# A change to a kernel

A Trainium2 kernel in raw Bass. Each change is traced through the code before it is run; then its result is given, and at the end why.

## The inputs

From the reference program:

~~~python
D_MODEL = 1024
BATCH = 1
SEQ = 256
DEPTH = 1
HEAD_DIM = 128
H_DELTA = D_MODEL // HEAD_DIM
DK_DELTA = HEAD_DIM
DV_DELTA = HEAD_DIM
CONV_WIDTH = 4
CHUNK = 64
H_DIFF = D_MODEL // HEAD_DIM
DH_DIFF = HEAD_DIM // 2
DV_DIFF = HEAD_DIM
Q_BLOCK = 128
N_BUCKETS = 32
MAX_DISTANCE = 128
N_EXPERTS = 32
TOP_K = 4
D_FF = D_MODEL
SWIGLU_LIMIT = 7.0
SWIGLU_ALPHA = 1.702
EXPERT_BLOCK = 256
EPS = 1e-6
W_DELTA_QK = H_DELTA * DK_DELTA
W_DELTA_V = H_DELTA * DV_DELTA
W_DIFF_QK = H_DIFF * 2 * DH_DIFF
W_DIFF_V = H_DIFF * DV_DIFF
CONV_CH = 2 * W_DELTA_QK + W_DELTA_V
IN_SPLITS = (W_DELTA_QK, W_DELTA_QK, W_DELTA_V, W_DELTA_V, H_DELTA, H_DELTA,
             W_DIFF_QK, W_DIFF_QK, W_DIFF_V, D_MODEL, D_MODEL)
D_IN = sum(IN_SPLITS)
kernel_name = 'hybrid_gdn_diffattn_moe_block'
_drawn_inputs = setup_inputs
def setup_inputs(seed: int = 0) -> dict:
    key = jax.random.key(seed)
    ks = jax.random.split(key, 24)
    def nrm(k, shape, scale):
        return scale * jax.random.normal(k, shape, jnp.float32)
    dt = jnp.exp(jax.random.uniform(ks[5], (DEPTH, H_DELTA), jnp.float32, math.log(1e-3), math.log(1e-1)))
    return {
        'x': nrm(ks[0], (BATCH, SEQ, D_MODEL), 1.0),
        'g_mix': 1.0 + nrm(ks[1], (DEPTH, D_MODEL), 0.02),
        'w_in': nrm(ks[2], (DEPTH, D_MODEL, D_IN), D_MODEL ** -0.5),
        'b_gate': nrm(ks[3], (DEPTH, 2, D_MODEL), 0.1),
        'conv_w': nrm(ks[4], (DEPTH, CONV_WIDTH, CONV_CH), CONV_WIDTH ** -0.5),
        'a_log': jnp.log(jax.random.uniform(ks[6], (DEPTH, H_DELTA), jnp.float32, 1.0, 16.0)),
        'dt_bias': dt + jnp.log(-jnp.expm1(-dt)),
        'g_delta_out': 1.0 + nrm(ks[7], (DEPTH, DV_DELTA), 0.02),
        'q_norm': 1.0 + nrm(ks[8], (DEPTH, DH_DIFF), 0.02),
        'k_norm': 1.0 + nrm(ks[9], (DEPTH, DH_DIFF), 0.02),
        'lambda_q1': nrm(ks[10], (DEPTH, DH_DIFF), 0.1),
        'lambda_k1': nrm(ks[11], (DEPTH, DH_DIFF), 0.1),
        'lambda_q2': nrm(ks[12], (DEPTH, DH_DIFF), 0.1),
        'lambda_k2': nrm(ks[13], (DEPTH, DH_DIFF), 0.1),
        'g_subln': 1.0 + nrm(ks[14], (DEPTH, DV_DIFF), 0.02),
        'rel_bias': nrm(ks[15], (N_BUCKETS, H_DIFF), 0.5),
        'w_o': nrm(ks[16], (DEPTH, D_MODEL, D_MODEL), D_MODEL ** -0.5),
        'g_ffn': 1.0 + nrm(ks[17], (DEPTH, D_MODEL), 0.02),
        'w_router': nrm(ks[18], (DEPTH, D_MODEL, N_EXPERTS), D_MODEL ** -0.5),
        'b_router': nrm(ks[19], (DEPTH, N_EXPERTS), 0.01),
        'w_up': nrm(ks[20], (DEPTH, N_EXPERTS, D_MODEL, 2 * D_FF), D_MODEL ** -0.5),
        'b_up': nrm(ks[21], (DEPTH, N_EXPERTS, 2 * D_FF), 0.02),
        'w_down': nrm(ks[22], (DEPTH, N_EXPERTS, D_FF, D_MODEL), D_FF ** -0.5),
        'b_down': nrm(ks[23], (DEPTH, N_EXPERTS, D_MODEL), 0.02),
    }
def setup_inputs(seed=0):
    import zlib
    import numpy as np
    out = dict(_drawn_inputs(seed))
    spreads = {}
    factors = {'lambda_q1': 5.385, 'b_up': 5.65, 'b_down': 6.483, 'g_delta_out': 3.145}
    for name, (base, spread) in spreads.items():
        noise = np.random.default_rng([zlib.crc32(name.encode()), seed]).standard_normal(out[name].shape)
        drawn = base * np.exp(spread * noise) if base else spread * noise
        out[name] = __import__('jax').numpy.asarray(drawn.astype(out[name].dtype))
    for name, factor in factors.items():
        out[name] = (out[name] * factor).astype(out[name].dtype)
    return out
~~~

## The kernel

This version passes the check below. Parts that the changes do not touch are left out, as marked.

~~~python
import math
from contextlib import ExitStack
import concourse.bass as bass
import numpy as np
from concourse import mybir
F32 = mybir.dt.float32
BF16 = mybir.dt.bfloat16
I32 = mybir.dt.int32
U32 = mybir.dt.uint32
ALU = mybir.AluOpType
ACT = mybir.ActivationFunctionType
AX_X = mybir.AxisListType.X
P = 128
EPS = 1e-6
LAM_INIT = 0.8 - 0.6 * math.exp(-0.3 * 0)
# ... lines 16 to 18 left out
TOP_K = 4
SLOTS = 64
# ... lines 21 to 28 left out
def block_kernel(nc, x, g_mix, w_in, b_gate, conv_w, a_log, dt_bias, g_delta_out, q_norm, k_norm,
                 lambda_q1, lambda_k1, lambda_q2, lambda_k2, g_subln, rel_bias, w_o, g_ffn,
                 w_router, b_router, w_up, b_up, w_down, b_down, out):
    _, T, D = x.shape
    NB = T // P
    KC = D // P
    H = D // P
    E = w_router.shape[2]
# ... lines 37 to 42 left out
    GROUPS = [C_K, C_Q, C_V, C_QD, C_KD, C_VD, C_Z, C_GA, C_GB]
    NPIECE = 2 * len(GROUPS)
    QD, KD, VD, Z, GA, GB = range(6)
    def w_place(n):
# ... lines 47 to 52 stand in the diff
    for g in (QD, KD, VD, Z, GA):
        items_b += [(g, b, n) for n in range(2) for b in range(NB)]
    items_b += [(GB, b, n) for b in range(NB) for n in range(2)]
    no_b = {it: i for i, it in enumerate(items_b)}
    after = {}
    def put(i, *its):
        after.setdefault(i, []).extend(its)
# ... lines 60 to 76 left out
    put(21, ("y3", 1))
    put(22, ("yt", 1))
    put(23, ("o0",))
    put(24, ("qs",))
    put(25, ("o1",))
# ... lines 82 to 92 stand in the diff
             21: [("kq", 1, 0)], 22: [("kq", 1, 1)]}
    for t in range(24):
# ... lines 95 to 101 left out
    USES_A = {"kq", "kt", "vt", "n2", "y1", "y2", "y3", "yt", "s1", "o0", "ks", "qs", "o1"}
    nA = {it: i for i, it in enumerate([it for it in sched if it[0] in USES_A])}
# ... lines 104 to 106 left out
    with ctx:
# ... lines 108 to 110 left out
        def sem(name):
            return ctx.enter_context(nc.semaphore(name))
        ring = sb("ring", [P, NSLOT, 4 * D])
        xt = sb("xt", [P, NB, D])
# ... lines 115 to 119 left out
        ident, tri, negm, gdor, gsubr = (consts[:, i, :] for i in range(5))
        bup3 = sb("bup3", [99, 2 * D], BF16)
# ... lines 122 to 124 left out
        ones_b = sb("ones_b", [P, P], BF16)
        iota_s = sb("iota_s", [P, P])
        iota_e = sb("iota_e", [P, E])
        seleye = sb("seleye", [96, 160], BF16)
        selE = sb("selE", [96, SLOTS], BF16)
        ones = sb("ones", [P, 1])
        par = sb("par", [P, 112])
        wba = sb("wba", [P, KC, 2 * H])
        sm = sb("sm", [P, 600])
        nr_i = sb("nr_i", [1, 2], I32)
# ... lines 135 to 139 left out
        T0 = heads_of(ring[:, 2, 0:2 * D])
        S0 = heads_of(ring[:, 2, 2 * D:])
        Mt = heads_of(ring[:, 3, 0:2 * D])
# ... lines 143 to 153 left out
        acc = ring[:, 5, 768:1536].rearrange("p (i t) -> p i t", i=3)
        sg = ring[:, 5, 1536:2304].rearrange("p (i t) -> p i t", i=3)
        sqb = ring[:, 5, 2304:3328].rearrange("p (i t) -> p i t", i=4)
        atq = ring[:, 5, 0:2 * D].rearrange("p (h t) -> p h t", h=H)
        atk = ring[:, 5, 2 * D:].rearrange("p (h t) -> p h t", h=H)
# ... lines 159 to 162 left out
        Tc_f = ring[0:64, 6, D:2 * D]
        tmp32 = ring[0:64, 6, 2 * D:3 * D]
        lgt = [ring[:, 6, 768 * i:768 * (i + 1)].rearrange("p (m k) -> p m k", m=2) for i in range(2)]
        aw = [ring[:, 6, 1536 + 384 * i:1536 + 384 * (i + 1)] for i in range(2)]
        aT = [ring[:, 6, 2304 + 384 * i:2304 + 384 * (i + 1)].rearrange("p (k q) -> p k q", k=3) for i in range(2)]
        tmpg = [ring[:, 6, 3 * D + 512 * i:3 * D + 512 * (i + 1)] for i in range(2)]
# ... lines 169 to 171 left out
        OD = xn
# ... lines 173 to 175 left out
        OD_h = heads_of(buf_a[:, :])
        gz = buf_c[:, :].rearrange("p (b d) -> p b d", b=NB)
# ... lines 178 to 180 left out
        pb = ctx.enter_context(nc.psum_tensor("pb", [P, 8, 512], F32))
# ... lines 182 to 187 left out
        m_dram = nc.dram_tensor("m_blocks", [64, 1024], F32)
        t_dram = nc.dram_tensor("t_blocks", [64, 1024], F32)
# ... lines 190 to 215 left out
        selg = moe2[:, 1792:2048].rearrange("p (b s) -> p b s", b=2)
        sel = moe3[:, 0:128].rearrange("p (b s) -> p b s", b=2)
        posm = moe3[:, 128:448].rearrange("p (b c) -> p b c", b=2)
        gate4 = moe3[:, 448:768].rearrange("p (b c) -> p b c", b=2)
        oh4 = moe3[:, 768:1024].rearrange("p (b j e) -> p b j e", b=2, j=4)
        lg = moe3[:, 1024:1088].rearrange("p (b e) -> p b e", b=2)
        gat = moe3[:, 1088:1152].rearrange("p (b e) -> p b e", b=2)
# ... lines 223 to 225 left out
        wtop = moe3[:, 1200:1208].rearrange("p (b e) -> p b e", b=2)
        s4, t4 = moe3[:, 1208:1210], moe3[:, 1210:1212]
        chob = moe3[:, 1216:1248].bitcast(BF16).rearrange("p (b e) -> p b e", b=2)
        x1T = hT
        xgt = hT[:, 0:2, :].rearrange("p c t -> p (c t)")
        idx_u = idx8.bitcast(U32)
        s_x = [sem(f"x_loaded_{b}") for b in range(NB)]
        s_par, s_small, s_lamld, s_rbld, s_wba = sem("params_loaded"), sem("small_loaded"), sem("lambdas_loaded"), sem("rel_bias_loaded"), sem("wba_loaded")
        s_rows = sem("gain_rows_loaded")
        s_piece = [sem(f"w_piece_loaded_{i}") for i in range(3)]
        s_used = sem("w_pieces_used")
        s_pool, s_dve, s_act = sem("pool_chain"), sem("dve_chain"), sem("act_chain")
        s_ident, s_const = sem("identity_built"), sem("constants_built")
        s_bupld, s_bup, s_bgst = sem("b_up_loaded"), sem("b_up_split"), sem("gate_bias_terms_placed")
        s_t5st, s_t5 = sem("t5_rows_stored"), sem("t5_bias_loaded")
# ... lines 241 to 247 stand in the diff
        s_kdd, s_kda, s_dif, s_dex = sem("kdec_difference"), sem("kdec_ready"), sem("decay_difference"), sem("decay_ready")
        s_psA, s_psAf = sem("psA_steps_done"), sem("psA_steps_taken")
        s_psB, s_psBf = sem("psB_steps_done"), sem("psB_steps_taken")
        s_mst, s_m32, s_tc, s_tst, s_t0 = sem("m_stored"), sem("m_blocks_loaded"), sem("inverse_blocks_ready"), sem("inverse_stored"), sem("inverse_loaded")
        s_tc0 = sem("inverse_blocks_started")
        s_t0z, s_off, s_s0 = sem("t0_zeroed"), sem("m_diagonal_cleared"), sem("s0_ready")
# ... lines 254 to 256 left out
        s_lam = sem("lambda_ready")
        s_lg, s_nm, s_ex = sem("logits_done"), sem("row_max_ready"), sem("exp_done")
# ... lines 259 to 265 stand in the diff
        s_cs, s_plan, s_gtt = sem("positions_summed"), sem("route_plan_ready"), sem("gates_transposed")
        s_ml, s_bdn, s_wrt = sem("moe_params_loaded"), sem("b_down_loaded"), sem("router_scaled")
        s_xtr1, s_x1T, s_xTl, s_zero, s_gpad = sem("x1_transposed"), sem("x1T_ready"), sem("last_x1T_ready"), sem("moe_tiles_zeroed"), sem("padded_gates_ready")
        s_sst = sem("x1_half_squares")
        s_slab = [sem(f"slab_loaded_{i}") for i in range(NSLOT)]
        s_sused = sem("slabs_used")
        s_sel, s_sele, s_selg = sem("token_selection_ready"), sem("bias_selection_ready"), sem("gate_selection_ready")
        s_gath, s_xgt, s_xtr = sem("tokens_gathered"), sem("gathered_rows_taken"), sem("gathered_transposed")
# ... lines 274 to 280 left out
        def w_piece(n):
            if n < NPIECE:
                c = GROUPS[n // 2] + 512 * (n % 2)
                return win[:, c:c + 512].rearrange("(k p) n -> p k n", p=P)
            return w_o[0][:, 512 * (n - NPIECE):512 * (n - NPIECE) + 512].rearrange("(k p) n -> p k n", p=P)
        def piece_at(n):
            return ring[:, w_place(n), :].rearrange("p (k n) -> p k n", n=512)
# ... lines 288 to 294 left out
        def _(sp):
# ... lines 296 to 300 left out
            def consumed(r, s):
                e, j = s // 6, s % 6
                if j == 3:
                    sp.wait_ge(s_up, r * E + e + 1)
                elif j == 5:
                    sp.wait_ge(s_dn, r * E + e + 1)
                else:
# ... lines 308 to 339 stand in the diff
                elif RING[i] == 6:
                    sp.wait_ge(s_gm, 24 - 4 * 3)
                elif RING[i] == 3:
                    sp.wait_ge(s_oar, 1)
# ... lines 344 to 350 stand in the diff
                consumed(0, s - NSLOT)
                load(s)
            sp.wait_ge(s_plan, 1)
            nr = sp.value_load(nr_i[0:1, 0:1], min_val=1, max_val=T // SLOTS)
            with sp.If(nr > 1):
# ... lines 356 to 367 left out
        def _(pool):
            n = [0]
            def link(ins):
                n[0] += 1
                ins.then_inc(s_pool, 1)
                pool.wait_ge(s_pool, n[0])
# ... lines 374 to 401 left out
            pool.dma_start(r_dram.ap(), rowbuf[:, None, 0:384].to_broadcast([8, P, 384])).then_inc(s_t5st, 16)
            pool.wait_ge(s_bupld, 16 * 4)
            for i in range(3):
                link(pool.tensor_copy(bup_t, bup_f))
                pool.dma_start(bup3[96 + i:97 + i, :], bup_t[96:97, :]).then_inc(s_bgst, 16)
                link(pool.tensor_copy(bup3[32 * i:32 * i + 32, :], bup_t[32 * i:32 * i + 32, :]))
                if i < 2:
                    pool.wait_ge(s_bgst, 16 * (i + 1))
# ... lines 410 to 416 stand in the diff
            link(ins)
            pool.sem_inc(s_t0z, 1)
            pool.dma_start(gffn_pairs.rearrange("p (j c) -> p j c", c=2), g_ffn[0].rearrange("(j p c) -> p j c", p=P, c=2)).then_inc(s_ml, 16)
            pool.dma_start(wrt[:, :, :], w_router[0].rearrange("(c p) e -> p c e", p=P)).then_inc(s_ml, 16)
            pool.dma_start(brow[:, :], b_router[0:1, :].to_broadcast([P, E])).then_inc(s_ml, 16)
# ... lines 422 to 424 left out
            pool.dma_start(bias5, bass.AP(r_dram, P - 1, [[383, P], [384 * P, H], [1, T]])).then_inc(s_t5, 16)
            link(pool.memset(Tc_f, 0.0))
            pool.memset(ring[0:64, 6, D:2 * D:33], 1.0).then_inc(s_tc0, 1)
# ... lines 428 to 434 left out
            for i, src in enumerate((qdt, kdt)):
                if i:
                    pool.wait_ge(s_red, 1)
                for j in range(4):
                    pool.wait_ge(s_pjf, 24 + 4 * i + j + 1)
                    _, b, n_ = items_b[4 * i + j]
# ... lines 441 to 453 left out
        def _(act_e):
            sc = nc.scalar
            n = [0]
            def link(ins):
                n[0] += 1
                ins.then_inc(s_act, 1)
                act_e.wait_ge(s_act, n[0])
# ... lines 461 to 469 left out
            def root(name, y, w):
                act_e.wait_ge(s_var, ROOTS.index(name) + 1)
                sc.activation(y, w, ACT.Sqrt).then_inc(s_root, 1)
# ... lines 473 to 475 left out
            act_e.dma_start(dtb, dt_bias[0:1, :].to_broadcast([P, H])).then_inc(s_small, 16)
            act_e.dma_start(alog, a_log[0:1, :].to_broadcast([P, H])).then_inc(s_small, 16)
            for i, src in enumerate((lambda_q1, lambda_k1, lambda_q2, lambda_k2)):
                act_e.dma_start(lamrow[:, i, :], src[0:1, :].to_broadcast([P, 64])).then_inc(s_lamld, 16)
            def tok2(ap):
# ... lines 481 to 491 stand in the diff
                    act_e.wait_ge(s_nmm, t - 3)
                sc.activation(tok2(sqb[:, t % 4, :]), silu_out(t), ACT.Square).then_inc(s_sq, 1)
# ... lines 494 to 499 stand in the diff
                    act_e.wait_ge(s_pj, t + 1)
                    if t >= 3:
# ... lines 502 to 512 stand in the diff
                    sc.activation(alog, alog, ACT.Exp)
                    sc.activation(t1, pb[:, 6, 384:416].rearrange("p (b n) -> p b n", b=2)[:, :, 0:H], ACT.Exp, scale=-1.0).then_inc(s_bact, 1)
                    act_e.wait_ge(s_bdve, 1)
                    link(sc.activation(t2, t2, ACT.Exp, scale=-1.0))
                    sc.activation(t2, t2, ACT.Ln, bias=1.0).then_inc(s_bact, 1)
                    act_e.wait_ge(s_lam, 1)
                    sc.activation(lamv[:, 0:2], lamv[:, 0:2], ACT.Exp).then_inc(s_lam, 1)
                elif it[0] == "gc":
                    act_e.wait_ge(s_gc, 1)
                    sc.activation(egc, gc, ACT.Exp).then_inc(s_bact, 1)
# ... lines 523 to 547 left out
                elif it[0] == "qt":
                    b = it[1]
                    act_e.wait_ge(s_psB, nB[it] + 1)
                    sc.copy(atq[:, :, b * P:(b + 1) * P], psB).then_inc(s_psBf, 1)
                elif it[0] == "pj" and it[2] == 1:
                    q = it[1]
                    g, b, n_ = items_b[q]
# ... lines 555 to 560 stand in the diff
                        act_e.wait_ge(s_psAf, nA[("vt", 1)] + 1)
                        sc.copy(vd[:, b, cols], src).then_inc(s_pjf, 1)
                    else:
                        i = q - no_b[(Z, 0, 0)]
# ... lines 565 to 576 stand in the diff
                    l = lgt[h % 2]
                    e_, nm_ = es[:, h % 2], nmx[:, h % 2]
                    for i in range(2):
# ... lines 580 to 599 stand in the diff
            for b in range(NB):
                for n_ in range(2):
                    mix_taken(b, n_)
            def half_squares(b, n_):
                act_e.wait_ge(s_x1, 2 * b + n_ + 1)
                sc.activation(moe2[:, 512 * n_:512 * n_ + 512], xt[:, b, 512 * n_:512 * n_ + 512], ACT.Square, accum_out=ssp[:, b, n_:n_ + 1]).then_inc(s_sst, 1)
            def take_turned(b, n_):
                act_e.wait_ge(s_xtr1, 2 * b + n_ + 1)
                sc.copy(x1T[:, 4 * n_:4 * n_ + 4, b * P:(b + 1) * P], pb[:, n_, :].rearrange("p (c t) -> p c t", c=4)).then_inc(s_x1T, 1)
# ... lines 609 to 617 left out
            for b in range(NB):
                act_e.wait_ge(s_top, b + 1)
                sc.activation(wtop[:, b, :], top8[:, b, 0:TOP_K], ACT.Exp, bias=t4[:, b:b + 1], accum_out=s4[:, b:b + 1]).then_inc(s_tex, 1)
            def take_rows(k):
# ... lines 622 to 629 stand in the diff
            nr = act_e.value_load(nr_i[0:1, 0:1], min_val=1, max_val=T // SLOTS)
            with act_e.Fori(0, nr) as r:
                with act_e.Fori(0, E) as e:
                    k = r * E + e
                    act_e.wait_ge(s_glu, k + 2)
                    sc.activation(sgm, glu, ACT.Sigmoid, scale=ALPHA).then_inc(s_sgm, 1)
                    act_e.wait_ge(s_gtr, k + 1)
                    act_e.wait_ge(s_comb, k + 1)
                    sc.copy(GT, pb[:, 2, 0:T]).then_inc(s_GT, 1)
# ... lines 639 to 645 left out
        def _(dve):
            v = nc.vector
            n = [0]
            def link(ins):
                n[0] += 1
                ins.then_inc(s_dve, 1)
                dve.wait_ge(s_dve, n[0])
            def roots(name, y, x_, w):
                v.reciprocal(w, x_).then_inc(s_var, 1)
# ... lines 655 to 657 left out
                link(v.tensor_scalar(w, w, -0.5, 1.5, ALU.mult, ALU.add))
                link(v.tensor_tensor(y, y, w, ALU.mult))
            dve.wait_ge(s_ss, NB)
            link(v.tensor_scalar(ss, ss, 1.0 / D, EPS, ALU.mult, ALU.add))
            roots("x", rr, ss, rt2)
# ... lines 663 to 669 stand in the diff
            link(v.scalar_tensor_tensor(out=qkn_c, in0=qkn_c, scalar=math.sqrt(64), in1=kn_c, op0=ALU.mult, op1=ALU.mult))
            for i in range(4):
                b, c0 = i // 2, 4 * (i % 2)
                dve.wait_ge(s_tr, i + 1)
                v.tensor_tensor(hT[:, c0:c0 + 4, b * P:(b + 1) * P], pb[:, 2 + i, :].rearrange("p (c t) -> p c t", c=4),
                                gmix_c[:, c0:c0 + 4, None].to_broadcast([P, 4, P]), ALU.mult).then_inc(s_hT, 1)
            def silu_out(t):
                return vT[:, t - 16, :].rearrange("p (b j) -> p b j", b=2) if t >= 16 else kqT[:, t % 8, :, t // 8, :]
            def tok2(ap):
                return ap.rearrange("p (b j) -> p b j", b=2)
            def conv(t):
                dve.wait_ge(s_pjf, t + 1)
                if t >= 3:
                    dve.wait_ge(s_silu, t - 2)
                a, src = acc[:, t % 3, :], raw[:, t % 3, :]
                tap = t ^ 8 if t < 16 else t
                link(v.tensor_scalar(a, src, conv_c[:, 3, tap:tap + 1], None, ALU.mult))
                for d in (1, 2, 3):
                    ins = v.scalar_tensor_tensor(out=a[:, d:], in0=src[:, 0:T - d], scalar=conv_c[:, 3 - d, tap:tap + 1], in1=a[:, d:], op0=ALU.mult, op1=ALU.add)
                    if d < 3:
                        link(ins)
                ins.then_inc(s_conv, 1)
# ... lines 692 to 698 stand in the diff
                for h in range(H):
                    ins = v.tensor_scalar(dst[:, h], psA[:, h], col[:, h:h + 1], None, ALU.mult)
                ins.then_inc(s_psAf, 1)
            for it in sched:
# ... lines 703 to 749 left out
                elif it[0] == "kq":
                    _, b, hf = it
# ... lines 752 to 835 left out
                elif it[0] == "oan":
                    dve.wait_ge(s_gm, 8)
# ... lines 838 to 841 left out
                elif it[0] == "pj" and it[2] == 1 and it[1] >= no_b[(Z, 0, 0)]:
# ... lines 843 to 845 left out
                    cols = slice(512 * n_, 512 * n_ + 512)
                    dve.wait_ge(s_pjf, 24 + q + 1)
# ... lines 848 to 858 stand in the diff
                    if h == 0:
# ... lines 860 to 862 left out
                    for m in range(2):
                        v.scalar_tensor_tensor(out=l[:, m, 0:T], in0=pb[:, 4 + m, 0:T], scalar=rqv[:, 1, h, m:m + 1], in1=bias5[:, h, :], op0=ALU.mult, op1=ALU.add)
                        ins = v.scalar_tensor_tensor(out=l[:, m, T:T + P], in0=pb[:, 4 + m, T:T + P], scalar=rqv[:, 0, h, m:m + 1], in1=bias5[:, h, P:T], op0=ALU.mult, op1=ALU.add)
                    link(ins)
# ... lines 867 to 873 stand in the diff
                    link(v.reciprocal(r_, es[:, h % 2]))
                    if h >= 2:
                        dve.wait_ge(s_atr, h - 1)
                    link(v.tensor_scalar(r_[:, 1:4:2], r_[:, 1:4:2], lamc[:, 0:1], None, ALU.mult))
                    for j, (lo, hi) in enumerate(((0, T), (T, T + P))):
# ... lines 879 to 897 left out
            def choose(b):
                dve.wait_ge(s_lr, b + 1)
                link(v.scalar_tensor_tensor(out=lg[:, b, :], in0=pb[:, 6 + b, 0:E], scalar=rr[:, b:b + 1], in1=brow[:, :], op0=ALU.mult, op1=ALU.add))
                link(v.max(top8[:, b, :], lg[:, b, :]))
                link(v.max_index(idx_u[:, b, :], top8[:, b, :], lg[:, b, :]))
                link(v.tensor_copy(idxf[:, b, :], idx_u[:, b, :]))
# ... lines 904 to 916 stand in the diff
            v.tensor_tensor(wrt[:, :, :], wrt[:, :, :], gffn_c[:, :, None].to_broadcast([P, KC, E]), ALU.mult).then_inc(s_wrt, 1)
# ... lines 918 to 923 left out
            v.tensor_copy(x1T[:, 4:8, P:T], pb[:, 1, :].rearrange("p (c t) -> p c t", c=4)).then_inc(s_xTl, 1)
            inverse_rms(1)
            choose(1)
            def select(col):
                for b in range(NB):
                    ins = v.tensor_scalar(sel[:, b, :], iota_s[:, 0:SLOTS], posm[:, b, col], rr[:, b:b + 1], ALU.is_equal, ALU.mult)
                ins.then_inc(s_sel, 1)
            dve.wait_ge(s_cs, 1)
# ... lines 932 to 959 stand in the diff
                if r:
                    v.tensor_scalar(posm[:, :, r * E:(r + 1) * E], posm[:, :, 0:E], float(-SLOTS * r), None, ALU.add)
                ins = v.tensor_copy(gate4[:, :, r * E:(r + 1) * E], gat)
            link(ins)
            nr = dve.value_load(nr_i[0:1, 0:1], min_val=1, max_val=T // SLOTS)
            with dve.Fori(0, nr) as r:
                with dve.Fori(0, E) as e:
                    k = r * E + e
                    dve.wait_ge(s_gath, k + 1)
# ... lines 969 to 990 left out
        def _(pe):
            mm = nc.tensor.matmul
# ... lines 993 to 1011 left out
            for it in sched:
# ... lines 1013 to 1072 left out
                elif it[0] == "kq":
                    _, b, hf = it
# ... lines 1075 to 1119 left out
                elif it[0] in ("qt", "ktd"):
# ... lines 1121 to 1123 left out
                    if it[0] == "qt":
                        pe.wait_ge(s_pjf, 24 + 4)
                    else:
                        pe.wait_ge(s_kds, b + 1)
                    src = qdt if it[0] == "qt" else kdt
                    for h in range(H):
                        ins = nc.tensor.transpose(psB[:, h], src[:, b, h * P:(h + 1) * P], ident)
                    ins.then_inc(s_psB, 1)
                elif it[0] == "a1":
                    h = it[1]
                    if h == 0:
# ... lines 1135 to 1144 stand in the diff
                    pe.wait_ge(s_aw, h + 1)
                    if h >= 1:
                        pe.wait_ge(s_aT, h)
                    for k in range(3):
                        ins = nc.tensor.transpose(pb[:, 6, k * P:(k + 1) * P], aw[h % 2][:, k * P:(k + 1) * P], ident)
                    ins.then_inc(s_atr, 1)
                elif it[0] == "a3":
                    h = it[1]
                    pe.wait_ge(s_aT, h + 1)
# ... lines 1154 to 1162 left out
            def mix_turn(b, n_):
# ... lines 1164 to 1166 left out
                else:
                    pe.wait_ge(s_ode, H)
# ... lines 1169 to 1171 left out
            def w_o_half(b, n_):
                if b == 0:
                    pe.wait_ge(s_piece[(NPIECE + n_) % 3], piece_count(NPIECE + n_))
# ... lines 1175 to 1180 stand in the diff
                pe.wait_ge(s_x1, 2 * b + n_ + 1)
                if b:
                    pe.wait_ge(s_x1T, n_ + 1)
                for c in range(4):
                    ins = nc.tensor.transpose(pb[:, n_, c * P:(c + 1) * P], xt[:, b, 512 * n_ + c * P:512 * n_ + (c + 1) * P], ident)
                ins.then_inc(s_xtr1, 1)
            def route(b, n_):
                if b and n_:
                    pe.wait_ge(s_xTl, 1)
                else:
                    pe.wait_ge(s_x1T, 2 * b + n_ + 1)
                for c in range(4 * n_, 4 * n_ + 4):
# ... lines 1193 to 1198 stand in the diff
            mix_turn(1, 0)
            w_o_half(0, 1)
# ... lines 1201 to 1205 left out
            pe.sem_inc(s_used, 1)
            turn(0, 1)
            pe.wait_ge(s_wrt, 1)
# ... lines 1209 to 1226 stand in the diff
            zero_r = ys[32:64, 0:256].bitcast(BF16)
            def open_sums(b):
                for n_ in range(2):
                    mm(pb[:, 4 + 2 * b + n_, :], zero_l, zero_r, start=True, stop=True, skip_group_check=True)
            def gather():
                for b in range(NB):
                    for n_ in range(2):
                        ins = mm(pb[64 * n_:64 * n_ + 64, 3, :], sel[:, b, :], xt[:, b, 512 * n_:512 * n_ + 512], start=(b == 0), stop=(b == NB - 1), skip_group_check=True)
                ins.then_inc(s_gath, 1)
            def turn_rows():
                for j in range(4):
                    ins = nc.tensor.transpose(pb[:, 3, j * P:(j + 1) * P], xgt[:, 2 * P * (j // 2) + j % 2:2 * P * (j // 2) + 2 * P:2], ident)
                ins.then_inc(s_xtr, 1)
            def combine():
                for b in range(NB):
                    for n_ in range(2):
# ... lines 1243 to 1258 stand in the diff
                    k = r * E + e
                    pe.wait_ge(s_sele, k + 1)
# ... lines 1261 to 1265 left out
                    for c in range(KC):
# ... lines 1267 to 1269 left out
                        for n_ in range(2):
                            for hf in range(2):
                                at_ = 2 * D * (c % 2) + (2 * hf + n_) * 512
# ... lines 1273 to 1293 left out
                    for c in range(KC):
# ... lines 1295 to 1300 left out
                        for hf in range(2):
                            at_ = j * 1024 + hf * 512
# ... lines 1303 to 1325 left out
~~~

## The check

Each version is built for the chip and then run in the instruction-level simulator with its race detector on. The run must end, and the outputs must be finite and agree with the reference within bounds. A version can fail by a data race, a semaphore race, a deadlock, NaN or inf, wrong values, a read of memory that it has not written, or a refusal by the build. The simulator fills memory that was never written with NaN and refuses most reads of bytes that still belong to an earlier tile.

## Change 1, to the kernel above

~~~diff
--- before.py
+++ after.py
@@ -47,6 +47,8 @@
         return 7 + n % 3
     RING = [0, 1, 2, 3, 4, 5, 6, 9, 7, 8]
     NSLOT = len(RING)
+    EARLY = {14: (0,), 15: (1,), 16: (2,), 17: (3, 4, 5)}
+    NEARLY = 6
     SLABS = 6 * E
     per_slot = [(SLABS - i + NSLOT - 1) // NSLOT for i in range(NSLOT)]
     items_b = []
@@ -82,11 +84,12 @@
     put(28, ("osum",))
     for h in range(H):
         put(20 + 2 * h, ("a1", h))
-        put(22 + 2 * h, ("a2", h))
-        put(23 + 2 * h, ("a3", h))
+        put(22 + 2 * h, ("aw", h))
+        put(23 + 2 * h, ("a2", h))
+        put(24 + 2 * h, ("a3", h))
     for i in after:
-        after[i].sort(key=lambda it: {"a2": 0, "a1": 2}.get(it[0], 1))
-    put(38, ("odn",))
+        after[i].sort(key=lambda it: {"aw": 0, "a2": 0, "a1": 2}.get(it[0], 1))
+    put(39, ("odn",))
     put(40, ("oan",))
     sched = []
     extra = {2: [("ba",)], 4: [("gc",)], 5: [("gr",)], 8: [("E",)], 12: [("nr", 0)], 19: [("kq", 0, 0)], 20: [("kq", 0, 1)],
@@ -241,7 +244,7 @@
         s_ss, s_xn, s_tr, s_hT = sem("row_squares"), sem("rows_normalised"), sem("transposes_done"), sem("hT_blocks_ready")
         s_ptr, s_parc = sem("params_transposed"), sem("params_ready")
         s_pj, s_pjf = sem("projections_done"), sem("projections_taken")
-        s_conv, s_sig, s_silu = sem("conv_done"), sem("conv_sigmoid_done"), sem("silu_done")
+        s_conv, s_sig, s_silu = sem("conv_done"), sem("conv_tanh_done"), sem("silu_done")
         s_sq, s_nmm = sem("norm_squares_ready"), sem("norm_sums_done")
         s_bap, s_bact, s_bdve = sem("beta_a_projected"), sem("beta_a_act_steps"), sem("beta_a_dve_steps")
         s_ug, s_gcp, s_gc, s_grow = sem("g_ready"), sem("gc_summed"), sem("gc_ready"), sem("gc_rows_turned")
@@ -259,7 +262,7 @@
         s_aw, s_atr, s_aT = sem("attn_weights_ready"), sem("attn_transposed"), sem("attnT_ready")
         s_od, s_ode = sem("attn_output_done"), sem("attn_output_taken")
         s_oap, s_oar = sem("oa_squared"), sem("oa_reduced")
-        s_gs, s_gm, s_gd = sem("gate_sigmoid_done"), sem("gate_product_done"), sem("gain_product_done")
+        s_gs, s_gm, s_gd = sem("gate_tanh_done"), sem("gate_product_done"), sem("gain_product_done")
         s_mix, s_mtr, s_mixT = sem("mix_ready"), sem("mix_transposed"), sem("mixT_ready")
         s_wo, s_x1 = sem("w_o_product_done"), sem("x1_ready")
         s_lr, s_top, s_tex, s_cho = sem("router_logits_done"), sem("top_values_ready"), sem("top_exp_done"), sem("choice_ready")
@@ -308,32 +311,8 @@
                     sp.wait_ge(s_sused, r * (4 * E) + 4 * e + (1, 2, 3, 0, 4)[j])
             def load(s):
                 sp.dma_start(slot(s), slab(s)).then_inc(s_slab[s % NSLOT], 16)
-            for b in range(NB):
-                sp.dma_start(xt[:, b, :], x[0, b * P:(b + 1) * P, :]).then_inc(s_x[b], 16)
-            for n in range(NPIECE + 2):
-                if n >= 3:
-                    sp.wait_ge(s_used, n - 2)
-                if n == 8:
-                    sp.wait_ge(s_psAf, nA[("kq", 1, 1)] + 1)
-                    for b in range(NB):
-                        for d in range(4):
-                            q = 32 * b + 8 * d
-                            sp.dma_start(bass.AP(m_dram, q * 1024, [[32, 32], [1024, 8], [1, 32]]), Mt[32 * d:32 * d + 32, b, :, 32 * d:32 * d + 32]).then_inc(s_mst, 16)
-                    sp.wait_ge(s_mst, 16 * 8)
-                    sp.wait_ge(s_bup, 1)
-                    sp.dma_start(ring[0:64, 6, 0:D], m_dram.ap()).then_inc(s_m32, 16)
-                sp.dma_start(piece_at(n), w_piece(n)).then_inc(s_piece[n % 3], 16)
-                if n == 10:
-                    sp.wait_ge(s_tc, 1)
-                    sp.dma_start(t_dram.ap(), Tc_f).then_inc(s_tst, 16)
-                    sp.wait_ge(s_tst, 16)
-                    sp.wait_ge(s_t0z, 1)
-                    for b in range(NB):
-                        for d in range(4):
-                            q = 32 * b + 8 * d
-                            sp.dma_start(T0[32 * d:32 * d + 32, b, :, 32 * d:32 * d + 32], bass.AP(t_dram, q * 1024, [[32, 32], [1024, 8], [1, 32]])).then_inc(s_t0, 16)
             def front_dead(i):
-                if RING[i] == 0:
+                if RING[i] <= 2:
                     sp.wait_ge(s_psAf, nA[("o1",)] + 1)
                 elif RING[i] in (4, 5):
                     sp.wait_ge(s_ode, H)
@@ -344,7 +323,34 @@
                     sp.wait_ge(s_ode, H)
                 elif RING[i] >= 7:
                     sp.wait_ge(s_used, {9: 18, 7: 19, 8: 20}[RING[i]])
-            for s in range(NSLOT):
+            for b in range(NB):
+                sp.dma_start(xt[:, b, :], x[0, b * P:(b + 1) * P, :]).then_inc(s_x[b], 16)
+            for n in range(NPIECE + 2):
+                if n >= 3:
+                    sp.wait_ge(s_used, n - 2)
+                if n == 8:
+                    sp.wait_ge(s_psAf, nA[("kq", 1, 1)] + 1)
+                    for b in range(NB):
+                        for d in range(4):
+                            q = 32 * b + 8 * d
+                            sp.dma_start(bass.AP(m_dram, q * 1024, [[32, 32], [1024, 8], [1, 32]]), Mt[32 * d:32 * d + 32, b, :, 32 * d:32 * d + 32]).then_inc(s_mst, 16)
+                    sp.wait_ge(s_mst, 16 * 8)
+                    sp.wait_ge(s_bup, 1)
+                    sp.dma_start(ring[0:64, 6, 0:D], m_dram.ap()).then_inc(s_m32, 16)
+                sp.dma_start(piece_at(n), w_piece(n)).then_inc(s_piece[n % 3], 16)
+                for s in EARLY.get(n, ()):
+                    front_dead(s)
+                    load(s)
+                if n == 10:
+                    sp.wait_ge(s_tc, 1)
+                    sp.dma_start(t_dram.ap(), Tc_f).then_inc(s_tst, 16)
+                    sp.wait_ge(s_tst, 16)
+                    sp.wait_ge(s_t0z, 1)
+                    for b in range(NB):
+                        for d in range(4):
+                            q = 32 * b + 8 * d
+                            sp.dma_start(T0[32 * d:32 * d + 32, b, :, 32 * d:32 * d + 32], bass.AP(t_dram, q * 1024, [[32, 32], [1024, 8], [1, 32]])).then_inc(s_t0, 16)
+            for s in range(NEARLY, NSLOT):
                 front_dead(s)
                 load(s)
             for s in range(NSLOT, SLABS):
@@ -410,7 +416,7 @@
                     link(pool.tensor_tensor(bup_f, bup_f, bup_t, ALU.subtract))
             pool.wait_ge(s_bgst, 16 * 3)
             pool.wait_ge(s_rows, 32)
-            link(pool.tensor_scalar(gsubr, gsubr, 1.0 - LAM_INIT, None, ALU.mult))
+            link(pool.tensor_scalar(gsubr, gsubr, 0.5 * (1.0 - LAM_INIT), None, ALU.mult))
             pool.sem_inc(s_bup, 1)
             for b in range(NB):
                 ins = pool.memset(T0[:, b], 0.0)
@@ -481,11 +487,11 @@
                 return ap.rearrange("p (b j) -> p b j", b=2)
             def silu_out(t):
                 return vT[:, t - 16, :].rearrange("p (b j) -> p b j", b=2) if t >= 16 else kqT[:, t % 8, :, t // 8, :]
-            def conv_sigmoid(t):
+            def conv_tanh(t):
                 act_e.wait_ge(s_conv, t + 1)
                 if t >= 3:
                     act_e.wait_ge(s_silu, t - 2)
-                sc.activation(sg[:, t % 3, :], acc[:, t % 3, :], ACT.Sigmoid).then_inc(s_sig, 1)
+                sc.activation(sg[:, t % 3, :], acc[:, t % 3, :], ACT.Tanh).then_inc(s_sig, 1)
             def square(t):
                 act_e.wait_ge(s_silu, t + 1)
                 if t >= 4:
@@ -494,6 +500,11 @@
             def takeA(it, dst, src=psA):
                 act_e.wait_ge(s_psA, nA[it] + 1)
                 sc.copy(dst, src).then_inc(s_psAf, 1)
+            def take_turned_weights(h):
+                act_e.wait_ge(s_atr, h + 1)
+                if h >= 2:
+                    act_e.wait_ge(s_od, h - 1)
+                sc.copy(aT[h % 2], pb[:, 6, 0:3 * P].rearrange("p (k q) -> p k q", k=3)).then_inc(s_aT, 1)
             for it in sched:
                 if it[0] == "tile":
                     t = it[1]
@@ -502,11 +513,11 @@
                         act_e.wait_ge(s_conv, t - 2)
                     sc.copy(raw[:, t % 3, :], pb[:, t % 2, 0:T]).then_inc(s_pjf, 1)
                     if t >= 1:
-                        conv_sigmoid(t - 1)
+                        conv_tanh(t - 1)
                     if 2 <= t < 18:
                         square(t - 2)
                 elif it[0] == "kt":
-                    conv_sigmoid(23)
+                    conv_tanh(23)
                 elif it[0] == "ba":
                     act_e.wait_ge(s_bap, 1)
                     act_e.wait_ge(s_small, 32)
@@ -555,6 +566,9 @@
                     src = pb[:, q % 2, :]
                     cols = slice(512 * n_, 512 * n_ + 512)
                     act_e.wait_ge(s_pj, 24 + q + 1)
+                    turned = [t for t in after.get(2 * q + 1, []) if t[0] == "a2"]
+                    for t in turned:
+                        take_turned_weights(t[1])
                     if g in (QD, KD):
                         sc.copy((qdt, kdt)[g][:, b, cols], src).then_inc(s_pjf, 1)
                     elif g == VD:
@@ -565,12 +579,12 @@
                         if i >= 2:
                             act_e.wait_ge(s_gm, i - 1)
                         if g == Z:
-                            sc.activation(tmpg[i % 2], src, ACT.Sigmoid)
+                            sc.activation(tmpg[i % 2], src, ACT.Tanh, scale=0.5)
                             if i == 0:
                                 act_e.wait_ge(s_red, 2)
-                            sc.copy(gz[:, b, cols], src).then_inc(s_pjf, 1)
+                            sc.mul(gz[:, b, cols], src, 0.25).then_inc(s_pjf, 1)
                         else:
-                            sc.activation(tmpg[i % 2], src, ACT.Sigmoid).then_inc(s_pjf, 1)
+                            sc.activation(tmpg[i % 2], src, ACT.Tanh, scale=0.5).then_inc(s_pjf, 1)
                 elif it[0] == "a1":
                     h = it[1]
                     act_e.wait_ge(s_nm, h + 1)
@@ -580,20 +594,13 @@
                         sc.activation(l[:, i, 0:T], l[:, i, 0:T], ACT.Exp, bias=nm_[:, i:i + 1], accum_out=e_[:, i:i + 1])
                         last = sc.activation(l[:, i, T:T + P], l[:, i, T:T + P], ACT.Exp, bias=nm_[:, 2 + i:3 + i], accum_out=e_[:, 2 + i:3 + i])
                     last.then_inc(s_ex, 1)
-                elif it[0] == "a2":
-                    h = it[1]
-                    act_e.wait_ge(s_atr, h + 1)
-                    if h >= 2:
-                        act_e.wait_ge(s_od, h - 1)
-                    sc.copy(aT[h % 2], pb[:, 6, 0:3 * P].rearrange("p (k q) -> p k q", k=3)).then_inc(s_aT, 1)
                 elif it[0] == "a3":
                     h = it[1]
                     act_e.wait_ge(s_od, h + 1)
                     for b in range(NB):
                         src = pb[:, 7, 256 * (h % 2) + b * P:256 * (h % 2) + (b + 1) * P]
                         sc.activation(junk[:, (h % 2) * 256 + b * P:(h % 2) * 256 + (b + 1) * P], src, ACT.Square, accum_out=odss[:, b, h:h + 1])
-                        last = sc.copy(OD_h[:, b, h], src)
-                    last.then_inc(s_ode, 1)
+                    sc.copy(OD_h[:, :, h], pb[:, 7, 256 * (h % 2):256 * (h % 2) + 256].rearrange("p (b j) -> p b j", b=NB)).then_inc(s_ode, 1)
             def mix_taken(b, n_):
                 act_e.wait_ge(s_mtr, 2 * b + n_ + 1)
                 sc.copy(mixT[:, 4 * n_:4 * n_ + 4, b * P:(b + 1) * P], pb[:, 6 + n_, :].rearrange("p (c t) -> p c t", c=4)).then_inc(s_mixT, 1)
@@ -622,8 +629,7 @@
                 act_e.wait_ge(s_gath, k + 1)
                 act_e.wait_ge(s_xtr, k)
                 sc.copy(xgt, pb[:, 3, :]).then_inc(s_xgt, 1)
-            act_e.wait_ge(s_gath, 1)
-            sc.copy(xgt, pb[:, 3, :]).then_inc(s_xgt, 1)
+            act_e.sem_inc(s_xgt, 1)
             act_e.wait_ge(s_gtt, 1)
             sc.copy(GT, pb[:, 2, 0:T]).then_inc(s_GT, 1)
             act_e.wait_ge(s_plan, 1)
@@ -663,7 +669,7 @@
             for b in range(NB):
                 v.tensor_scalar(xn[:, b, :], xt[:, b, :], rr[:, b:b + 1], None, ALU.mult).then_inc(s_xn, 1)
             dve.wait_ge(s_ptr, 1)
-            v.tensor_copy(par[:, 0:96], pb[:, 6, 0:96])
+            v.tensor_scalar(par[:, 0:96], pb[:, 6, 0:96], 0.5, None, ALU.mult)
             v.tensor_copy(qkn_c, pb[:, 6, 144:145])
             v.tensor_copy(kn_c, pb[:, 6, 145:146])
             link(v.tensor_copy(par[:, 96:112], pb[:, 6, 128:144]))
@@ -692,7 +698,7 @@
                 dve.wait_ge(s_conv, t + 1)
             def silu(t):
                 dve.wait_ge(s_sig, t + 1)
-                v.tensor_tensor(silu_out(t), tok2(acc[:, t % 3, :]), tok2(sg[:, t % 3, :]), ALU.mult).then_inc(s_silu, 1)
+                v.scalar_tensor_tensor(out=silu_out(t), in0=tok2(sg[:, t % 3, :]), scalar=1.0, in1=tok2(acc[:, t % 3, :]), op0=ALU.add, op1=ALU.mult).then_inc(s_silu, 1)
             def takeA(it):
                 dve.wait_ge(s_psA, nA[it] + 1)
             def per_head(dst, col):
@@ -848,11 +854,11 @@
                     if g == GA and b == 0 and n_ == 0:
                         dve.wait_ge(s_gd, 2)
                     if g == GB:
-                        link(v.tensor_tensor(OD[:, b, cols], OD[:, b, cols], tmpg[i % 2], ALU.mult))
+                        link(v.scalar_tensor_tensor(out=OD[:, b, cols], in0=tmpg[i % 2], scalar=1.0, in1=OD[:, b, cols], op0=ALU.add, op1=ALU.mult))
                         v.tensor_tensor(OD[:, b, cols], OD[:, b, cols], OA[:, b, cols], ALU.add).then_inc(s_mix, 1)
                         dve.sem_inc(s_gm, 1)
                     else:
-                        v.tensor_tensor(gz[:, b, cols], gz[:, b, cols], tmpg[i % 2], ALU.mult).then_inc(s_gm, 1)
+                        v.scalar_tensor_tensor(out=gz[:, b, cols], in0=tmpg[i % 2], scalar=1.0, in1=gz[:, b, cols], op0=ALU.add, op1=ALU.mult).then_inc(s_gm, 1)
                 elif it[0] == "a1":
                     h = it[1]
                     dve.wait_ge(s_lg, h + 1)
@@ -867,7 +873,7 @@
                     v.tensor_reduce(mx[:, h % 2, 0:2], l[:, :, 0:T], AX_X, ALU.max)
                     link(v.tensor_reduce(mx[:, h % 2, 2:4], l[:, :, T:T + P], AX_X, ALU.max))
                     v.tensor_scalar(nmx[:, h % 2], mx[:, h % 2], -1.0, None, ALU.mult).then_inc(s_nm, 1)
-                elif it[0] == "a2":
+                elif it[0] == "aw":
                     h = it[1]
                     l, r_ = lgt[h % 2], ers[:, h % 2]
                     dve.wait_ge(s_ex, h + 1)
@@ -904,13 +910,13 @@
                 link(v.tensor_tensor(oh4[:, b], iota_e[:, None, :].to_broadcast([P, TOP_K, E]), idxf[:, b, 0:TOP_K, None].to_broadcast([P, TOP_K, E]), ALU.is_equal))
                 v.tensor_reduce(chob[:, b, :], oh4[:, b].rearrange("p j e -> p e j"), AX_X, ALU.max).then_inc(s_cho, 1)
                 v.tensor_scalar(t4[:, b:b + 1], top8[:, b, 0:1], -1.0, None, ALU.mult).then_inc(s_top, 1)
-            def gates(b):
-                dve.wait_ge(s_tex, b + 1)
-                link(v.reciprocal(s4[:, b:b + 1], s4[:, b:b + 1]))
-                link(v.tensor_scalar(wtop[:, b, :], wtop[:, b, :], s4[:, b:b + 1], None, ALU.mult))
-                dve.wait_ge(s_cho, b + 1)
-                link(v.tensor_tensor(oh4[:, b], oh4[:, b], wtop[:, b, :, None].to_broadcast([P, TOP_K, E]), ALU.mult))
-                link(v.tensor_reduce(gat[:, b, :], oh4[:, b].rearrange("p j e -> p e j"), AX_X, ALU.add))
+            def gates():
+                dve.wait_ge(s_tex, NB)
+                link(v.reciprocal(s4, s4))
+                link(v.tensor_tensor(wtop, wtop, s4[:, :, None].to_broadcast([P, NB, TOP_K]), ALU.mult))
+                dve.wait_ge(s_cho, NB)
+                link(v.tensor_tensor(oh4, oh4, wtop[:, :, :, None].to_broadcast([P, NB, TOP_K, E]), ALU.mult))
+                link(v.tensor_reduce(gat, oh4.rearrange("p b j e -> p b e j"), AX_X, ALU.add))
             residual(0, 0)
             residual(0, 1)
             dve.wait_ge(s_ml, 16 * 3)
@@ -932,28 +938,27 @@
             pos = pb[:, 0, 64:128].rearrange("p (b e) -> p b e", b=2)
             link(v.scalar_tensor_tensor(out=posm[:, :, 0:E], in0=pos, scalar=1.0, in1=chob, op0=ALU.add, op1=ALU.mult))
             select(slice(0, 1))
+            v.tensor_copy(selE[:, :], seleye[:, 0:1].to_broadcast([96, SLOTS])).then_inc(s_sele, 1)
+            gates()
+            dve.wait_ge(s_zero, 1)
+            v.tensor_copy(selg[:, :, 0:E], gat)
+            v.tensor_copy(selg[:, :, 64:64 + E], gat).then_inc(s_gpad, 1)
             link(v.tensor_reduce(maxc, pb[:, 0, 128:160], AX_X, ALU.max))
             link(v.tensor_scalar(nrnd, maxc, float(SLOTS), 1.0, ALU.is_gt, ALU.add))
             for r in range(2, T // SLOTS):
                 link(v.scalar_tensor_tensor(out=nrnd, in0=maxc, scalar=float(SLOTS * r), in1=nrnd, op0=ALU.is_gt, op1=ALU.add))
             v.tensor_copy(nr_i[0:1, 0:1], nrnd[0:1, 0:1]).then_inc(s_plan, 1)
-            gates(0)
-            gates(1)
-            dve.wait_ge(s_zero, 1)
-            v.tensor_copy(selg[:, :, 0:E], gat)
-            v.tensor_copy(selg[:, :, 64:64 + E], gat).then_inc(s_gpad, 1)
-            v.tensor_copy(selE[:, :], seleye[:, 0:1].to_broadcast([96, SLOTS])).then_inc(s_sele, 1)
             def take_gathered():
                 v.tensor_tensor(xg.rearrange("p (h j) s -> p j h s", h=2), pb[:, 3, :].rearrange("p (j h s) -> p j h s", j=4, h=2),
                                 gffn_pairs.rearrange("p (h j) -> p j h", h=2)[:, :, :, None].to_broadcast([P, 4, 2, SLOTS]), ALU.mult).then_inc(s_xg, 1)
+            dve.wait_ge(s_gath, 1)
+            take_gathered()
             dve.wait_ge(s_plan, 1)
             dve.wait_ge(s_sele, 1)
             dve.wait_ge(s_bdn, 32)
             for s_ in (s_ys, s_glu, s_lin):
                 dve.sem_inc(s_, 1)
             dve.sem_inc(s_actT, 2)
-            dve.wait_ge(s_xtr, 1)
-            take_gathered()
             v.memset(posm[:, :, P:160], -1.0)
             v.memset(gate4[:, :, P:160], 0.0)
             for r in range(T // SLOTS):
@@ -1135,10 +1140,11 @@
                         pe.wait_ge(s_psBf, 4)
                     else:
                         pe.wait_ge(s_nm, h)
+                    rows = [slice(64 * m, 64 * m + 64) for m in range(2)]
                     for m in range(2):
-                        rows = slice(64 * m, 64 * m + 64)
-                        mm(pb[:, 4 + m, 0:T], atq[rows, h, P:T], atk[rows, h, :], start=True, stop=True)
-                        ins = mm(pb[:, 4 + m, T:T + P], atq[rows, h, 0:P], atk[rows, h, 0:P], start=True, stop=True)
+                        mm(pb[:, 4 + m, 0:T], atq[rows[m], h, P:T], atk[rows[m], h, :], start=True, stop=True)
+                    for m in range(2):
+                        ins = mm(pb[:, 4 + m, T:T + P], atq[rows[m], h, 0:P], atk[rows[m], h, 0:P], start=True, stop=True)
                     ins.then_inc(s_lg, 1)
                 elif it[0] == "a2":
                     h = it[1]
@@ -1175,6 +1181,8 @@
                 if n_ == 0:
                     pe.wait_ge(s_mixT, 2 * b + 2)
                 for c in range(KC):
+                    if b and n_ and c == 4:
+                        turn(1, 0)
                     ins = mm(pb[:, 2 + 2 * b + n_, :], mixT[:, c, b * P:(b + 1) * P], piece_at(NPIECE + n_)[:, c, :], start=(c == 0), stop=(c == KC - 1))
                 ins.then_inc(s_wo, 1)
             def turn(b, n_):
@@ -1193,6 +1201,9 @@
                     ins = mm(pb[:, 6 + b, 0:E], x1T[:, c, b * P:(b + 1) * P], wrt[:, c, :], start=(c == 0), stop=(c == KC - 1))
                 if n_:
                     ins.then_inc(s_lr, 1)
+            def awake(n, bank=2):
+                for _ in range(n):
+                    mm(pb[:, bank, :], ones_b[0:96, :], bup3[0:96, 0:512], start=True, stop=True)
             mix_turn(0, 0)
             mix_turn(0, 1)
             w_o_half(0, 0)
@@ -1209,18 +1220,20 @@
             route(0, 0)
             route(0, 1)
             w_o_half(1, 1)
+            route(1, 0)
             pe.wait_ge(s_wo, 4)
             pe.sem_inc(s_used, 1)
-            turn(1, 0)
             turn(1, 1)
-            route(1, 0)
+            awake(4)
             route(1, 1)
+            awake(8)
             pe.wait_ge(s_cho, NB)
             mm(pb[:, 0, 64:96], tri_b[:, :], chob[:, 0, :], start=True, stop=True)
             mm(pb[:, 0, 96:128], ones_b[:, :], chob[:, 0, :], start=True, stop=False)
             mm(pb[:, 0, 96:128], tri_b[:, :], chob[:, 1, :], start=False, stop=True)
             mm(pb[:, 0, 128:160], ones_b[:, :], chob[:, 0, :], start=True, stop=False)
             mm(pb[:, 0, 128:160], ones_b[:, :], chob[:, 1, :], start=False, stop=True).then_inc(s_cs, 1)
+            awake(4)
             pe.wait_ge(s_bdn, 32)
             pe.wait_ge(s_zero, 1)
             zero_l = ys[32:64, 0:64].bitcast(BF16)
@@ -1243,16 +1256,22 @@
                         rows = slice(64 * n_, 64 * n_ + 64)
                         ins = mm(pb[:, 4 + 2 * b + n_, :], GT[rows, b * P:(b + 1) * P], ys[rows, :], start=False, stop=True, skip_group_check=True)
                 return ins
+            def gather_turned():
+                for c in range(KC):
+                    rows = slice(2 * P * (c // 2) + c % 2, 2 * P * (c // 2) + 2 * P, 2)
+                    for b in range(NB):
+                        ins = mm(pb[:, 3, c * SLOTS:(c + 1) * SLOTS], xt[:, b, rows], sel[:, b, :], start=(b == 0), stop=(b == NB - 1))
+                return ins
             pe.wait_ge(s_sel, 1)
-            gather()
+            gather_turned().then_inc(s_gath, 1)
+            pe.sem_inc(s_xtr, 1)
             open_sums(0)
-            pe.wait_ge(s_xgt, 1)
-            turn_rows()
             open_sums(1)
             pe.wait_ge(s_gpad, 1)
             for b in range(NB):
                 ins = nc.tensor.transpose(pb[:, 2, b * P:(b + 1) * P], selg[:, b, :], ident)
             ins.then_inc(s_gtt, 1)
+            awake(3, 1)
             nr = pe.value_load(nr_i[0:1, 0:1], min_val=1, max_val=T // SLOTS)
             with pe.Fori(0, nr) as r:
                 for e in range(E):
~~~

### Trace

1. Hunks in order.
- `EARLY`, `NEARLY`: slabs 0 to 5 load during the piece loop. `front_dead` waits on `o1` for ring places 0 to 2.
- Schedule: `aw` at 22+2h, `a2` at 23+2h, `a3` at 24+2h, `odn` at 39.
- Semaphore labels renamed only.
- SP: the piece loop moves below `front_dead`, with early loads into `ring`, `s_slab`.
- Pool: `gsubr` gets a factor 0.5.
- ACT: Tanh for Sigmoid (`sg`, `tmpg`), `gz` scaled by 0.25, `aT` copy moved into `pj`, one `OD_h` copy per head, first `xgt` copy replaced by `act_e.sem_inc(s_xgt, 1)`.
- DVE: `par[:, 0:96]` halved, `(sg + 1) * acc`, `(tmpg + 1) * …`, `gates()` for both blocks, `selE`/`gates`/`selg` moved ahead of the `nr_i` chain, `take_gathered` after `s_gath`.
- PE: `a1` matmuls regrouped (banks 4, 5), `turn(1, 0)` inside `w_o_half`, `awake` (banks 2, 1), `gather_turned` (bank 3), `pe.sem_inc(s_xtr, 1)`.

2. Early slabs: can SP block a piece that its own wait needs? At n=14 slab 0 waits for `o1`, put at 25. The Z items are q=12..15, indices 24 to 31, and need pieces 12 and 13, already sent. At n=17 slabs 3 to 5 wait for `s_oar` and `s_ode >= 8`; head 7's `a3` is at 38, inside GA (pieces 14, 15). Piece 18 serves only `w_o`. No cycle. Slots 0 to 5 go to places 0 to 5 and pieces 14 to 19 to 7, 8, 9, so they do not collide. The other tenants of places 0 and 1 are in left-out lines.

3. Attention order. For h=0: `a1` at 20, `aw` at 22, `a2` at 23, `a3` at 24. In ACT, q=11 looks up `after.get(23)` and finds `("a2", 0)`, so it waits `s_atr >= 1` before copying q=11. Does PE wait for q=11's copy before the transposes? Its `a2` waits `s_aw >= 1`, and `s_aT` only for h>=1. DVE's `aw` 0 comes one index earlier and needs `s_ex >= 1` from `a1` 0. For h=7, `a2` is at 37 (q=18); it waits `s_aT >= 7`, produced at q=17, and ACT waits `s_od >= 6`, from `a3` 5 at 34. `aw` h reads `es[:, h % 2]` before `a1` h+2 reuses it. This order closes.

4. `a1` on PE: four matmuls, now bank 4, 5, 4, 5. The two row halves write different banks, each is a group of its own, and columns 0:256 keep their data when the later `start=True` clears bits only. The Trainium skill's TensorE page has matmuls completing in program order, so the increment on the last covers all four.

5. Tanh algebra. With c the conv output, `acc` = c/2 and (1 + tanh(c/2))·c/2 = c·sigmoid(c). Z: 0.25·z·(1+tanh(z/2)) is half of silu; GA multiplies by twice a sigmoid, so the product is right. GB multiplies `OD` by twice a sigmoid, and `gsubr` carries the 0.5. Values agree.

6. `gates()`: `s4` [P,2] broadcasts over `wtop` [P,2,4]; `oh4` is [P,2,4,32], three free dims, as `take_gathered` already uses. `s_cho >= 2` means both reductions to `chob` have read `oh4` before it is overwritten. It closes.

7. PE `awake(4)` and `awake(8)` write bank 2 after `turn`'s `s_x1` waits, which follow the residual that took bank 2. `awake(3, 1)` writes bank 1 after `s_xTl`, DVE's read of it. `turn(1, 0)` at c=4 writes bank 0 while the group is in bank 5, and waits `s_x1 >= 3`, which needs the third `s_wo`, not the fourth. All close.

8. The DVE reorder. Old order: `v.tensor_copy(nr_i[0:1, 0:1], ...).then_inc(s_plan, 1)`, then the gates with their links, then the second `selg` copy `.then_inc(s_gpad, 1)`. New order: `s_gpad` is raised first, then the `maxc` reduction, `nrnd`, the loop r=2,3 and the `nr_i` copy: five instructions, four linked.
Who reads `nr_i`? SP has `sp.wait_ge(s_plan, 1)`, ACT `act_e.wait_ge(s_plan, 1)`, DVE `dve.wait_ge(s_plan, 1)`. PE has `nr = pe.value_load(nr_i[0:1, 0:1], ...)`.

9. Does PE wait on `s_plan` anywhere before that? The lines from `route(0, 0)` to the load are all printed. The waits are `s_wo`, those inside `turn`/`route`, `s_cho`, `s_bdn`, `s_zero`, `s_sel`, `s_gpad`. None is `s_plan`. In the old text `s_gpad` stood behind the `nr_i` write on DVE, with linked instructions between, so it carried the order. Now `s_gpad = 1` says nothing of `nr_i`.
Can `s_sel` or `s_cho` carry it? Both are raised earlier still on DVE. After `s_gpad`, PE issues two transposes and three `awake` matmuls, none of which waits on DVE, then loads the register. DVE's write and PE's read of the same word are unordered on every schedule.

10. `gather_turned`. Position c in bank 3 holds columns `256*(c//2) + c%2 + 2p`. `take_gathered` reads "(j h s)", so c = 2j+h, and stores into `xg` place 4h+j. Does the old path put the same columns there? `turn_rows` put at (j, h) the columns 512h + 256(j//2) + j%2 + 2p. At c=1 (j=0, h=1) the old value starts at column 512, the new one at column 1. `xg` place 4 therefore gets place 1's columns, times `gffn_pairs` of place 4. The first expert's input is permuted: wrong values, but met only at the output comparison.

11. Handshake for k=0: `act_e.sem_inc(s_xgt, 1)` and `pe.sem_inc(s_xtr, 1)` replace one increment each, keeping the totals. `take_gathered` waits `s_gath >= 1`, on the last matmul. Closed.

12. Ranking. The unordered `nr_i` access comes first and holds on every schedule: PE's load is released by `s_gpad`, raised before the five instructions that produce `nr_i`. The word may even still be unwritten then, but the fault is the missing order. The permuted `xg` of step 10 would fail the values later. Forecast: a data race on `nr_i` between DVE's copy and PE's `value_load`.

Verdict before the run: it fails with a data race (chance of passing: 3 in 100).

### Result

The version failed with a data race.

~~~text
RaceCondition: Single-core race (core 0)
READ(nr_i) without proper synchronization with prior op WRITE(nr_i) which is DVE instruction #553, but this READ is only synchronized with DVE instructions through #548.
Prior Instruction I-2932 : DVE TensorCopy wait:S[dve_chain]>=257 out=[dt.int32@nr_i_set:[[2, 1], [1, 1]]] in=[dt.float32@sm_set+557:[[600, 1], [1, 1]]]  update:S[route_plan_ready]++1
Current Instruction I-4190 :  PE TensorLoad out=[R[PE_tmp_load_nr_i_4189]] in=[dt.int32@nr_i_set:[[2, 1], [1, 1]]] 
~~~

## Trying a fix

Steps 8 and 9: DVE #553, the `nr_i` copy raising `route_plan_ready`, lies past #548, the last DVE instruction that PE's load I-4190 is ordered behind. PE needs its own `s_plan` wait. Step 10's misplaced columns are a separate, hidden fault, mended too.

~~~diff
--- before.py
+++ after.py
@@ -1261,5 +1261,6 @@
                     rows = slice(2 * P * (c // 2) + c % 2, 2 * P * (c // 2) + 2 * P, 2)
                     for b in range(NB):
-                        ins = mm(pb[:, 3, c * SLOTS:(c + 1) * SLOTS], xt[:, b, rows], sel[:, b, :], start=(b == 0), stop=(b == NB - 1))
+                        at_ = (2 * (c % 4) + c // 4) * SLOTS
+                        ins = mm(pb[:, 3, at_:at_ + SLOTS], xt[:, b, rows], sel[:, b, :], start=(b == 0), stop=(b == NB - 1))
                 return ins
             pe.wait_ge(s_sel, 1)
@@ -1273,4 +1274,5 @@
             ins.then_inc(s_gtt, 1)
             awake(3, 1)
+            pe.wait_ge(s_plan, 1)
             nr = pe.value_load(nr_i[0:1, 0:1], min_val=1, max_val=T // SLOTS)
             with pe.Fori(0, nr) as r:
~~~

`s_plan` is raised by the `nr_i` copy itself, and DVE needs nothing from PE between `s_gpad` and that copy, so the wait closes without a cycle. Column group c = 4h+j now lands at 2j+h, where `take_gathered` reads it; the eight places stay distinct within bank 3. The remaining risk is a further ordering fault in the left-out expert loop, where the earlier `take_gathered` and the replaced increments meet lines not printed. Chance of passing: 83 in 100.

The patched version passed the check.

The run confirms that with both hunks the program ends without a race and its values agree with the reference; the patched version was not run on a chip. The wait cures the race and gives up only PE's chance to enter the expert loop before the plan is written; `awake(3, 1)` still precedes it. The column hunk was not run alone, so the pass does not prove it separately. The guessed risk in the left-out expert loop did not show.

## Why change 1 failed

In the kernel before the change, the copy into `nr_i` stood ahead of `gates(0)` and both `selg` copies on DVE, so PE's wait on `s_gpad` covered it as well.

The deciding rule is in the Trainium skill's architecture page: engines run in parallel and are ordered only by semaphores. By that rule a chip could load a stale loop count for `pe.Fori(0, nr)`, so the harm is real, though not run.

The trace in hindsight. Steps 8 and 9 decided it, and the message and the pass bear them out.

Step 10 named a second fault by counting columns, and the recount agrees with it. The patched version places block c at j = c % 4, h = c // 4, which is where the `(j h s)` read expects it. The failing run stopped at the race, so the wrong values were never seen in a run.

Step 2 left the other tenants of ring places 0 and 1 to left-out lines; the pass shows no fault there in the simulator.

To carry over. When a semaphore increment is moved earlier on its engine, list every consumer that relied on it for writes now issued after it, and check that each such consumer still waits, directly or through other waits, for an increment that is ordered after the write; the increment of the write itself is the plainest choice.
